# A change to a kernel

A Trainium2 kernel in Tile. Each change is traced through the code before it is run; then its result is given, and at the end why.

## The inputs

From the reference program:

~~~python
D_MODEL = 1024
BATCH = 1
SEQ = 2048
DEPTH = 1
N_MIXERS = 2
N_MEM = 256
MEM_HEADS = 4
MEM_HD = 64
SB_HEADS = 12
SB_HD = 64
SB_BLOCK = 128
HG_HEADS = 6
HG_DK = 128
HG_DV = 128
HG_CHUNK = 64
D_FF = 4 * D_MODEL
D_MIX = SB_HEADS * SB_HD + MEM_HEADS * MEM_HD
SB_PROJ = 3 * SB_HEADS * SB_HD + MEM_HEADS * MEM_HD
HG_PROJ = 2 * HG_HEADS * HG_DK + 2 * HG_HEADS * HG_DV + MEM_HEADS * MEM_HD
N_LAYERS_A = (DEPTH + N_MIXERS - 1) // N_MIXERS
N_LAYERS_B = (DEPTH + N_MIXERS - 2) // N_MIXERS
DN_ALPHA = (2 * DEPTH) ** 0.25
DN_BETA = (8 * DEPTH) ** -0.25
LN_EPS = 1e-5
RMS_EPS = 1e-6
kernel_name = "hybrid_stickbreak_hgrn2_memxattn_deepnorm"
_drawn_inputs = setup_inputs
def setup_inputs(seed: int = 0) -> dict:
    key = jax.random.key(seed)
    ks = jax.random.split(key, 16)
    d_hg = HG_HEADS * HG_DK
    nrm = jax.random.normal
    return {
        "x": nrm(ks[0], (BATCH, SEQ, D_MODEL), jnp.float32),
        "mem": nrm(ks[1], (BATCH, N_MEM, D_MODEL), jnp.float32),
        "w_in_sb": nrm(ks[2], (N_LAYERS_A, D_MODEL, SB_PROJ), jnp.float32) * D_MODEL ** -0.5,
        "w_in_hg": nrm(ks[3], (N_LAYERS_B, D_MODEL, HG_PROJ), jnp.float32) * D_MODEL ** -0.5,
        "w_mem_kv": nrm(ks[4], (DEPTH, D_MODEL, 2 * MEM_HEADS * MEM_HD), jnp.float32) * D_MODEL ** -0.5,
        "lower_bounds": 1.0 + 0.1 * nrm(ks[5], (DEPTH, d_hg), jnp.float32),
        "hg_norm_g": 1.0 + 0.05 * nrm(ks[6], (N_LAYERS_B, HG_HEADS * HG_DV), jnp.float32),
        "w_out": nrm(ks[7], (DEPTH, D_MIX, D_MODEL), jnp.float32) * (D_MIX ** -0.5 * DN_BETA),
        "ln_mix_g": 1.0 + 0.05 * nrm(ks[8], (DEPTH, D_MODEL), jnp.float32),
        "ln_mix_b": 0.02 * nrm(ks[9], (DEPTH, D_MODEL), jnp.float32),
        "w_up": nrm(ks[10], (DEPTH, D_MODEL, D_FF), jnp.float32) * D_MODEL ** -0.5,
        "w_down": nrm(ks[11], (DEPTH, D_FF, D_MODEL), jnp.float32) * (D_FF ** -0.5 * DN_BETA),
        "ln_ffn_g": 1.0 + 0.05 * nrm(ks[12], (DEPTH, D_MODEL), jnp.float32),
        "ln_ffn_b": 0.02 * nrm(ks[13], (DEPTH, D_MODEL), jnp.float32),
    }
def setup_inputs(seed=0):
    import zlib
    import numpy as np
    out = dict(_drawn_inputs(seed))
    spreads = {}
    factors = {'ln_mix_b': 2.728, 'ln_ffn_b': 2.755}
    for name, (base, spread) in spreads.items():
        noise = np.random.default_rng([zlib.crc32(name.encode()), seed]).standard_normal(out[name].shape)
        drawn = base * np.exp(spread * noise) if base else spread * noise
        out[name] = __import__('jax').numpy.asarray(drawn.astype(out[name].dtype))
    for name, factor in factors.items():
        out[name] = (out[name] * factor).astype(out[name].dtype)
    return out
~~~

## The kernel

This version passes the check below. Parts that the changes do not touch are left out, as marked.

~~~python
import math
from contextlib import ExitStack, nullcontext
import concourse.bass as bass
import concourse.tile as tile
from concourse import mybir
from concourse.masks import make_identity
from concourse._compat import with_exitstack
F32 = mybir.dt.float32
F16 = mybir.dt.float16
BF16 = mybir.dt.bfloat16
AF = mybir.ActivationFunctionType
ALU = mybir.AluOpType
AX = mybir.AxisListType
P = 128
C = 512
HD = 64
ALPHA = 2.0 ** 0.25
EPS = 1e-5
SX = 2.0 ** 5
SW = 2.0 ** 11
SP = 2.0 ** 14
SH = 2.0 ** 2
SD = 2.0 ** 12
ISQ = 1.0 / SW
SCORE = HD ** -0.5 / (SX * SX)
ISSUE = mybir.DependencyInfo(mybir.DependencyClass.NoSync, mybir.DependencyReason.DATA)
MASKED = -(2.0 ** 66)
@with_exitstack
def trunk_layer(ctx: ExitStack, tc: tile.TileContext, x, mem, w_in, w_kv, w_out,
                g1, b1, w_up, w_down, g2, b2, out):
    nc = tc.nc
    V, A, G, T = nc.vector, nc.scalar, nc.gpsimd, nc.tensor
    S, D = x.shape
    KT = D // P
    NM = mem.shape[0]
    NMB = NM // P
    MF = w_kv.shape[1] // 2
    SBW = (w_in.shape[1] - MF) // 3
    NP = SBW // P
    MP = MF // P
    NKO = w_out.shape[0] // P
    FF = w_up.shape[1]
    NF = FF // P
    NT = S // P
    NC = S // C
    TB = C // P
    NH = D // C
    HB = KT // 2
    sb = ctx.enter_context(tc.tile_pool(name="sb", bufs=1))
    banks = ExitStack()
    pools = {}
    def open_banks(**bufs):
        banks.close()
# ... lines 54 to 67 stand in the diff
        return pools["ps"].tile([P, C], F32, tag=tag, name=name, bufs=pools["bufs"][tag])
    free_banks = [("pj",)]
    bank_i = [0]
    def pst_any(name):
        bank_i[0] += 1
        return pst(free_banks[0][bank_i[0] % len(free_banks[0])], name)
    idf = sb.tile([P, P], F32, name="idf")
    make_identity(nc, idf)
    idb = sb.tile([P, P], BF16, name="idb")
    make_identity(nc, idb)
    mask = sb.tile([P, P], BF16, name="mask")
    G.memset(mask, MASKED)
    G.affine_select(out=mask, in_=mask, pattern=[[1, P]], compare_op=ALU.is_ge, fill=0.0,
# ... lines 81 to 90 stand in the diff
            V.tensor_copy(w[:, 0, :], src)
            G.tensor_tensor(w[:, 1, :], src, w[:, 0, :], ALU.subtract)
        else:
            A.activation(w[:, 0, :], src, AF.Copy, scale=scale)
            V.scalar_tensor_tensor(w[:, 1, :], src, scale, w[:, 0, :], ALU.mult, ALU.subtract)
# ... lines 96 to 126 stand in the diff
            V.scalar_tensor_tensor(lo, src, scale, hi, ALU.mult, ALU.subtract)
    xT = {}
    def make_xT(store, src_tiles, c, nm):
        for h in range(2):
            for j in range(2):
                t = sbt("X", [P, HB, C], F16, f"{nm}{j}{c}_{h}")
# ... lines 133 to 139 stand in the diff
    def xs(store, c, j, k, sl=slice(0, C)):
        return store[c, j, k][:, sl]
    PASSES = ((0, 0), (0, 1), (1, 0))
    def stack_pairs(dst_a, dst_b, t):
        nc.sync.dma_start(dst_a[0:HD], t[0:HD, 0, :])
        nc.sync.dma_start(dst_a[HD:P], t[0:HD, 1, :])
        nc.sync.dma_start(dst_b[0:HD], t[HD:P, 0, :])
        nc.sync.dma_start(dst_b[HD:P], t[HD:P, 1, :])
    mT = []
    kvm = []
    def mem_load():
        kvm.append(sbt("g", [P, 2, 2 * MP * NM], F16, "kvm"))
        memt = []
        for m in range(NMB):
            t = sbt("st", [P, D], F32, f"mem{m}")
            nc.sync.dma_start(t, mem[m * P:(m + 1) * P, :])
# ... lines 156 to 162 stand in the diff
                                memt[m][:, (2 * k2 + kk) * P:(2 * k2 + kk + 1) * P], idf)
            ptv = pt.rearrange("p (k m) -> p k m", m=NM)
            split_ps(mT[0][:, 2 * k2:2 * k2 + 2, :], mT[1][:, 2 * k2:2 * k2 + 2, :], ptv, SX)
    def km():
        return kvm[0][:, 0].rearrange("p (h m) -> p h m", m=NM)
# ... lines 168 to 173 stand in the diff
            for a, b in PASSES:
                T.matmul(pp[:, :NM], lhsT=wt[:, a, k, :], rhs=mT[b][:, k, :], start=n == 0, stop=n == 3 * KT - 1)
                n += 1
        t = sbt("tt", [P, 2, C], F16, f"kmt{hp}")
# ... lines 178 to 183 stand in the diff
            for k in range(KT):
                for a, b in PASSES:
                    T.matmul(pp[:, m * P:(m + 1) * P], lhsT=mT[b][:, k, m * P:(m + 1) * P], rhs=wt[:, a, k, :],
                             start=n == 0, stop=n == 3 * KT - 1)
                    n += 1
# ... lines 189 to 191 left out
    kv_work += [(mem_values, hp, MF + hp * P, f"wvm{hp}") for hp in range(MP)]
    def load_x(c):
        xtile = []
        for i in range(c * TB, (c + 1) * TB):
            t = sbt("g", [P, D], F32, f"x{i}")
# ... lines 197 to 271 stand in the diff
                    for h in range(2):
                        for j in range(2):
                            T.matmul(z[:, h * NM:(h + 1) * NM], lhsT=q[:, 2 * h + j, i * P:(i + 1) * P],
                                     rhs=km()[:, 2 * hp + h, :], start=j == 0, stop=j == 1)
                    zv = z.rearrange("p (h m) -> p h m", h=2)
                    mx = sb.tile([P, 2], F32, name="mx", bufs=4)
                    V.tensor_reduce(mx, zv, axis=AX.X, op=ALU.max)
                    nmx = sb.tile([P, 2], F32, name="nmx", bufs=4)
                    V.tensor_scalar(nmx, mx, -SCORE, None, ALU.mult)
                    e = sbt("et", [P, C], F32, f"em{hp}_{c}_{i}")
                    sm = sb.tile([P, 2], F32, name="sm", bufs=4)
                    for h in range(2):
                        A.activation(e[:, h * NM:(h + 1) * NM], zv[:, h, :], AF.Exp, bias=nmx[:, h:h + 1],
                                     scale=SCORE, accum_out=sm[:, h:h + 1])
                    rs = sb.tile([P, 2], F32, name="rs", bufs=4)
                    V.reciprocal(rs, sm)
# ... lines 288 to 294 stand in the diff
                            lambda h, j: pT[:, :, 2 * (h * NMB + m) + j, :], 0, m == 0, m == NMB - 1)
# ... lines 296 to 371 stand in the diff
            for n in range(NH):
                gb[nm, n] = tiles[n][k]
                nc.sync.dma_start(gb[nm, n], t[n * C:(n + 1) * C].rearrange("(o d) -> o d", o=1).broadcast_to([P, C]))
    def ln_stats(mv, r, name):
        st = sb.tile([P, NH, 6], F32, name="lnst", bufs=3)
        for n in range(NH):
            V.bn_stats(st[:, n, :], r[:, n * C:(n + 1) * C])
        V.bn_aggr(mv, st)
    def ln_rstd(mv, n, eps):
        ve = sb.tile([P, TB], F32, name="lnve", bufs=4)[:, :n]
        V.tensor_scalar(ve, mv[:, :, 1], eps, None, ALU.add)
        sd = sb.tile([P, TB], F32, name="lnsd", bufs=4)[:, :n]
        A.activation(sd, ve, AF.Sqrt)
        rs = sb.tile([P, TB], F32, name="lnrs", bufs=4)[:, :n]
        V.reciprocal(rs, sd)
        t = sb.tile([P, TB], F32, name="lnt", bufs=4)[:, :n]
        V.tensor_tensor(t, rs, rs, ALU.mult)
        V.tensor_tensor(t, t, ve, ALU.mult)
        V.tensor_scalar(t, t, -0.5, 1.5, ALU.mult, ALU.add)
        V.tensor_tensor(rs, rs, t, ALU.mult)
        return rs
    def ln_apply(r, mean, rstd, late):
        nb = sb.tile([P, 1], F32, name="lnnb", bufs=4)
        V.tensor_scalar(nb, mean, rstd, -1.0, ALU.mult, ALU.mult)
        A.activation(r, r, AF.Identity, bias=nb, scale=rstd)
        for n in range(NH):
# ... lines 398 to 450 stand in the diff
    A21, B12 = S1, T1
    def split_sb(hi, lo, src, scale):
        with early():
            A.activation(hi, src, AF.Copy, scale=scale)
            V.scalar_tensor_tensor(lo, src, scale, hi, ALU.mult, ALU.subtract)
    def left_operands(half, rows, bank, tiles):
        c0, c1 = 2 * half, 2 * half + 1
        for n, s in enumerate((A11, S2, S1, A12, S3, A22, S4)):
            nm = f"op{half}_{s}"
            if n % 2:
                tiles[s] = sbt("pw", [P, TB, 2 * HB, P], F16, nm)
            else:
                tiles[s] = [sbt("g", [P, TB, HB, P], F16, f"{nm}_{j}") for j in range(2)]
        def put(s, i, src):
            if isinstance(tiles[s], list):
                pt = pst(bank, f"ot{half}_{s}_{i}")
# ... lines 467 to 469 left out
                return
            t = sbt("p2", [P, 2, C], F16, f"ot{half}_{s}_{i}")
            split_sb(t[:, 0], t[:, 1], src, SX)
            with early():
# ... lines 474 to 480 stand in the diff
                V.tensor_tensor(tmp[1], tmp[0], a0[:, :C], ALU.subtract)
            put(S2, i, tmp[1])
            put(S1, i, tmp[0])
            put(A12, i, a0[:, C:])
# ... lines 485 to 495 left out
        def diff(x, y, n):
            t = view(sbt("p2", [P, C], F32, f"t{n}_{name}"))
            G.tensor_tensor(t, x, y, ALU.subtract)
            return t
# ... lines 500 to 504 left out
    def up(half, fp, ops, hl, wr, g, plain):
        nm = f"{half}_{fp}"
# ... lines 507 to 533 left out
        def activate(t, s, src=None):
            A.activation(t, t if src is None else src, AF.Relu, scale=math.sqrt(SH) / (SX * SW))
            if s is not None:
                A.activation(hl[s][:, g, 0, :], t, AF.Square)
            A.activation(t, t, AF.Square)
            if s is not None:
                V.tensor_tensor(hl[s][:, g, 1, :], t, hl[s][:, g, 0, :], ALU.subtract)
# ... lines 541 to 547 stand in the diff
            V.tensor_tensor(s2, s1, h11, ALU.subtract)
            put(S2, s2)
            V.tensor_tensor(h21, h11, h21, ALU.subtract)
            put(S3, h21)
            V.tensor_tensor(h12, h12, s2, ALU.subtract)
            put(S4, h12)
        ba = pst("bk", f"upa{nm}")
# ... lines 555 to 568 stand in the diff
        V.tensor_tensor(u3, bb, u1, ALU.add)
        V.tensor_tensor(u3, bc, u3, ALU.add)
        prod(bb, A22, rt4, False)
        V.tensor_tensor(u1, bb, u1, ALU.add)
# ... lines 573 to 588 left out
    def down(half, n, hl, wr, first, plain):
        c0, c1 = 2 * half, 2 * half + 1
        done = []
        def prod(i, bank, s, r, start):
            m = 0
            for g in range(n):
                for a, b in PASSES:
                    mm = T.matmul(bank, lhsT=hl[s][:, g, a, i * P:(i + 1) * P], rhs=wr[r][:, g, b, :],
                                  start=start and m == 0, stop=m == 3 * n - 1, skip_group_check=not start)
                    if plain and start and m == 0 and len(done) > 3:
                        tc.add_manual_dep(mm.ins, done[-4].ins.name, ISSUE, reason="bank by bank")
                    m += 1
            done.append(mm)
        def add(i, c, h, t, u):
            sl = acc[c * TB + i][:, h * C:(h + 1) * C]
            if first:
                V.scalar_tensor_tensor(sl, sl, ALPHA * SH * SD, t, ALU.mult, ALU.add)
            else:
                V.tensor_tensor(sl, sl, t, ALU.add)
            if u is not None:
                G.tensor_tensor(sl, sl, u, ALU.add)
# ... lines 610 to 619 left out
        for i0 in range(0, TB, 2):
            u1 = {}
# ... lines 622 to 628 left out
            for i in (i0, i0 + 1):
                nm = f"{half}_{i}"
                bb = pst("bk", f"dnb{nm}")
                bc = pst("bk", f"dnc{nm}")
                prod(i, bb, S2, T2, True)
                u2 = sbt("et", [P, C], F32, f"v2_{nm}")
# ... lines 635 to 641 stand in the diff
                add(i, c0, 1, bc, u2)
                prod(i, bb, A22, T4, False)
                add(i, c1, 0, bb, u1[i])
            yield
            yield
    def finish(tbs):
        n = len(tbs)
        mv = sb.tile([P, 2, 2], F32, name="mv2", bufs=3)[:, :n]
        for j, tb in enumerate(tbs):
            ln_stats(mv[:, j, :], acc[tb], f"f{tb}")
        rs = ln_rstd(mv, n, EPS * (SH * SD) ** 2)
        for j, tb in enumerate(tbs):
# ... lines 654 to 658 left out
            for h in range(NH):
                sl = a[:, h * C:(h + 1) * C]
# ... lines 661 to 663 left out
    def fill(units, n):
        while n > 0 and units:
            try:
                next(units[0])
                n -= 1
# ... lines 669 to 738 stand in the diff
            wr = [sbt("g", [P, GROUP, 2, C], F16, f"wr{half}_{f0}_{s}") for s in range(7)]
            last = fps[-1] == NFP - 1
            for g, fp in enumerate(fps):
                up(half, fp, ops, hl, wr, g, last)
# ... lines 743 to 748 left out
            work = down(half, len(fps), hl, wr, f0 == 0, last)
            behind = None
            if last and half + 1 < NC // 2:
                ops = {}
# ... lines 753 to 767 left out
_OUTS = [((1, 2048, 1024), 'float32')]
# ... lines 769 to 775 left out
    arrays, args = {}, []
# ... lines 777 to 780 left out
    for i, (shape, dtype) in enumerate(_OUTS):
# ... lines 782 to 786 left out
    got = tuple(r.results[0][f"out_{i}_dram"] for i in range(len(_OUTS)))
    return got[0]
~~~

## The check

Each version is built for the chip and then run in the instruction-level simulator with its race detector on. The run must end, and the outputs must be finite and agree with the reference within bounds. A version can fail by a data race, a semaphore race, a deadlock, NaN or inf, wrong values, a read of memory that it has not written, or a refusal by the build. The simulator fills memory that was never written with NaN and refuses most reads of bytes that still belong to an earlier tile. Tile gives a tile its slot at its first write; tiles of one tag take their slots in the order in which the code first writes them, while other ready work may be reordered; a deadlock over slots is found when the kernel is built. The race detector takes semaphore waits and drains, with what follows from them, as order. Queue order serves between TensorE's matmuls and transposes, except in the row-tile case below; on another engine it does not order a compute instruction's write after an earlier compute instruction's read, whatever the distance. It also counts as data races, when nothing orders them, two engines on one PSUM bank and 32-partition quadrant, reads included; two matmuls from different row tiles of one tiling mode into one bank and quadrant; and two Pool instructions in which different Q7 cores both read or both write the same 16 partitions, the cores being counted from each operand's start partition. A wait on an engine's compute instruction covers its earlier compute instructions. Most reads of SBUF or PSUM bytes last written under another tensor's name are refused, padding included.

## Change 1, to the kernel above

~~~diff
--- before.py
+++ after.py
@@ -54,14 +54,10 @@
         pools["ps"] = banks.enter_context(tc.tile_pool(name="ps", bufs=1, space=bass.MemoryType.PSUM))
         pools["bufs"] = bufs
     ctx.callback(banks.close)
-    open_banks(z=3, pt=2, av=1, pj=2)
+    open_banks(z=4, pt=1, av=1, pj=2)
     dr = ctx.enter_context(tc.tile_pool(name="dr", bufs=1, space=bass.MemoryType.DRAM))
-    DMA_ROWS = [(h, i) for h in range(2) for i in (0, 1, 2, 3)]
-    DMA_DIAG = [(h, 3) for h in range(2)]
-    DMA_MEM = [0, 1, 2, 3]
-    BY_FIRST = ((), (0, 2, 4, 6))
-    BY_LAST = ((), (0, 2, 4, 6))
-    BUFS = dict(X=16, g=15, st=3, ws=5, et=5, be=3, p2=6, tt=2, pw=3, g2=1)
+    DMA_DIAG = (3,)
+    BUFS = dict(X=16, g=15, st=3, ws=5, et=7, p2=6, tt=2, pw=4)
     def sbt(tag, shape, dt, name):
         return sb.tile(shape, dt, tag=tag, name=name, bufs=BUFS[tag])
     def pst(tag, name):
@@ -81,10 +77,17 @@
                     base=0, channel_multiplier=-1)
     zero = sb.tile([P, 1], F32, name="zero")
     V.memset(zero, 0.0)
-    NCT = 3
-    cts = [sb.tile([P, C], F32, name=f"ct{i}") for i in range(NCT)]
-    ct_i = [0]
     hot = [0]
+    clock = [None]
+    due = {}
+    def later(n, fn):
+        if clock[0] is None:
+            fn()
+        else:
+            due.setdefault(clock[0] + n, []).append(fn)
+    def run(work):
+        for _ in work:
+            pass
     def split_w(w, src, scale, on_pool):
         if on_pool:
             V.tensor_scalar(src, src, scale, None, ALU.mult)
@@ -96,31 +99,27 @@
         return w
     def early():
         return tc.high_priority() if hot[0] else nullcontext()
-    def load_cols(w, c0, name, on_pool=True):
-        s = sbt("st", [P, KT, P], F32, name + "s")
+    W = {}
+    def load_w(key, src, shape, n, tag="ws"):
+        s = sbt("st", shape, F32, f"s{key}")
+        w = sbt(tag, [P, 2, D], F16, f"w{key}")
+        W[key] = w
         with early():
-            nc.sync.dma_start(s, w[:, c0:c0 + P].rearrange("(k p) f -> p k f", p=P))
-            wt = split_w(sbt("ws", [P, 2, D], F16, name), s.rearrange("p k f -> p (k f)"), SW, on_pool)
-        return wt.rearrange("p j (k f) -> p j k f", f=P)
-    trail = []
-    pace = {}
-    def mark(ins, cost):
-        trail.append(((trail[-1][0] if trail else 0.0) + cost, ins))
-    def set_pace(total, lead):
-        pace.clear()
-        if trail and total:
-            pace.update(marks=list(trail), total=total, lead=lead, done=0.0, at=0)
-    def paced(ins, cost):
-        if not pace:
-            return
-        marks = pace["marks"]
-        want = (pace["done"] / pace["total"] - pace["lead"]) * marks[-1][0]
-        pace["done"] += cost
-        if want <= 0:
-            return
-        while pace["at"] + 1 < len(marks) and marks[pace["at"] + 1][0] <= want:
-            pace["at"] += 1
-        tc.add_manual_dep(ins.ins, marks[pace["at"]][1].ins.name, ISSUE, reason="paced")
+            nc.sync.dma_start(s, src)
+        flat = s if len(shape) == 2 else s.rearrange("p k f -> p (k f)")
+        def high():
+            with early():
+                V.tensor_scalar(flat, flat, SW, None, ALU.mult)
+                V.tensor_copy(w[:, 0, :], flat)
+                later(1, low)
+        def low():
+            with early():
+                G.tensor_tensor(w[:, 1, :], flat, w[:, 0, :], ALU.subtract)
+        later(n, high)
+    def load_cols(w, c0, key, n=5):
+        load_w(key, w[:, c0:c0 + P].rearrange("(k p) f -> p k f", p=P), [P, KT, P], n)
+    def cols(key):
+        return W[key].rearrange("p j (k f) -> p j k f", f=P)
     def split_ps(hi, lo, src, scale):
         with early():
             A.activation(hi, src, AF.Copy, scale=scale)
@@ -133,7 +132,7 @@
                 for k in range(HB):
                     store[c, j, h * HB + k] = t[:, k, :]
             for k in range(h * HB, (h + 1) * HB):
-                pt = pst("pt", f"xt{c}_{k}")
+                pt = pst(("pt", "z")[k % 2], f"xt{c}_{k}")
                 for i in range(TB):
                     T.transpose(pt[:, i * P:(i + 1) * P], src_tiles[i][:, k * P:(k + 1) * P], idf)
                 split_ps(store[c, 0, k], store[c, 1, k], pt, SX)
@@ -156,7 +155,7 @@
             memt.append(t)
         mT.extend(sbt("ws", [P, KT, NM], F16, f"mT{j}") for j in range(2))
         for k2 in range(KT // 2):
-            pt = pst("pt", f"mt{k2}")
+            pt = pst(("pt", "z")[k2 % 2], f"mt{k2}")
             for kk in range(2):
                 for m in range(NMB):
                     T.transpose(pt[:, kk * NM + m * P:kk * NM + (m + 1) * P],
@@ -168,6 +167,7 @@
     def vm():
         return kvm[0][:, 1].rearrange("p (m h j f) -> p m h j f", m=NMB, h=MP, j=2)
     def mem_keys(hp, wt):
+        wt = cols(wt)
         pp = pst_any(f"kmp{hp}")
         n = 0
         for k in range(KT):
@@ -178,6 +178,7 @@
         split_ps(t[:, 0, :NM], t[:, 1, :NM], pp[:, :NM], ISQ)
         stack_pairs(km()[:, 2 * hp, :], km()[:, 2 * hp + 1, :], t[:, :, :NM])
     def mem_values(hp, wt):
+        wt = cols(wt)
         pp = pst_any(f"vmp{hp}")
         for m in range(NMB):
             n = 0
@@ -197,75 +198,71 @@
             nc.sync.dma_start(t, x[i * P:(i + 1) * P, :])
             xtile.append(t)
         make_xT(xT, xtile, c, "xT")
-    def proj_cols(wt, c, name):
-        pp = pst_any(name)
+    def proj_cols(key, c, pp):
+        wt = cols(key)
         n = 0
         for a, b in PASSES:
             for k in range(KT):
-                mm = T.matmul(pp, lhsT=wt[:, a, k, :], rhs=xs(xT, c, b, k), start=n == 0, stop=n == 3 * KT - 1)
-                if k == 0:
-                    paced(mm, KT * C)
+                T.matmul(pp, lhsT=wt[:, a, k, :], rhs=xs(xT, c, b, k), start=n == 0, stop=n == 3 * KT - 1)
                 n += 1
-        return pp
-    def q_chunk(wt, c, name):
-        pp = proj_cols(wt, c, "p" + name)
-        t = sbt("tt", [P, 2, C], F16, "t" + name)
-        split_ps(t[:, 0, :], t[:, 1, :], pp, ISQ)
+                yield C
+    def q_chunk(key, c, name):
+        pp = pst_any("p" + name)
         q = sbt("g", [P, 4, C], F16, name)
-        for h in range(2):
-            for d in range(2):
-                nc.sync.dma_start(q[d * HD:(d + 1) * HD, 2 * h:2 * h + 2, :], t[h * HD:(h + 1) * HD, :, :])
-        return q
+        qq[name] = q
+        yield from proj_cols(key, c, pp)
+        def evict():
+            t = sbt("tt", [P, 2, C], F16, "t" + name)
+            split_ps(t[:, 0, :], t[:, 1, :], pp, ISQ)
+            later(1, lambda: move(t))
+        def move(t):
+            for h in range(2):
+                for d in range(2):
+                    nc.sync.dma_start(q[d * HD:(d + 1) * HD, 2 * h:2 * h + 2, :], t[h * HD:(h + 1) * HD, :, :])
+        later(1, evict)
     mix = [dr.tile([TB, P, NKO, 2, P], F16, name=f"mix{c}") for c in range(NC)]
     def store_mix(av, c, ko, name, end=None):
         t = sbt("p2", [P, TB, 2, P], F16, name)
         avv = av.rearrange("p (t n) -> p t n", n=P)
-        with tc.high_priority():
-            if end is None:
-                split_ps(t[:, :, 0, :], t[:, :, 1, :], avv, 1.0 / SP)
-            else:
-                o = sbt("be", [P, TB, P], F32, "o" + name)
-                V.scalar_tensor_tensor(o, avv, 1.0 / SP, end[:, :, None].broadcast_to([P, TB, P]), ALU.mult, ALU.add)
-                A.activation(t[:, :, 0, :], o, AF.Copy)
-                G.tensor_tensor(t[:, :, 1, :], o, t[:, :, 0, :], ALU.subtract)
-        nc.sync.dma_start(mix[c][:, :, ko, :, :].rearrange("t p j n -> p t j n"), t)
-    rows_done = [0]
-    rows_by = [BY_FIRST]
-    def weights_T(dst, w, name, by_dma):
+        def store():
+            nc.sync.dma_start(mix[c][:, :, ko, :, :].rearrange("t p j n -> p t j n"), t)
+        if end is None:
+            split_ps(t[:, :, 0, :], t[:, :, 1, :], avv, 1.0 / SP)
+            store()
+            return
+        o = sbt("et", [P, TB, P], F32, "o" + name)
+        V.scalar_tensor_tensor(o, avv, 1.0 / SP, end[:, :, None].broadcast_to([P, TB, P]), ALU.mult, ALU.add)
+        def high():
+            A.activation(t[:, :, 0, :], o, AF.Copy)
+            G.tensor_tensor(t[:, :, 1, :], o, t[:, :, 0, :], ALU.subtract)
+            later(1, store)
+        later(1, high)
+    def weights_T(dst, w, name, by_dma, low=None):
         n = w.shape[1] // P
+        src = w.rearrange("p (n s) -> p n s", s=P)
         if by_dma:
             t = sbt("p2", [P, 2 * TB, P], F16, name)
-            src = w.rearrange("p (n s) -> p n s", s=P)
-            to = t
-        else:
-            pt = pst("pt", "p" + name)
-            for i in range(n):
-                mark(T.transpose(pt[:, i * P:(i + 1) * P], w[:, i * P:(i + 1) * P], idf), 2 * P)
-            src = pt.rearrange("p (n s) -> p n s", s=P)[:, :n, :]
-            to = dst
-        hi, lo = to[:, 0:2 * n:2, :], to[:, 1:2 * n:2, :]
-        if by_dma:
-            r = rows_done[0] % 8
-            rows_done[0] += 1
-            if r in rows_by[0][0]:
-                V.tensor_copy(hi, src)
-            else:
-                A.activation(hi, src, AF.Copy)
-            (G if r in rows_by[0][1] else V).tensor_tensor(lo, src, hi, ALU.subtract)
-        else:
-            split_ps(hi, lo, src, 1.0)
-        if by_dma:
+            hi, lo = t[:, 0:2 * n:2, :], t[:, 1:2 * n:2, :]
+            A.activation(hi, src, AF.Copy)
+            (low or V).tensor_tensor(lo, src, hi, ALU.subtract)
             nc.sync.dma_start(dst[:, :2 * n, :], t[:, :2 * n, :].rearrange("p n s -> p (n s)"), transpose=True)
+            return
+        pt = pst("pt", "p" + name)
+        for i in range(n):
+            T.transpose(pt[:, i * P:(i + 1) * P], w[:, i * P:(i + 1) * P], idf)
+        ptv = pt.rearrange("p (n s) -> p n s", s=P)[:, :n, :]
+        later(1, lambda: split_ps(dst[:, 0:2 * n:2, :], dst[:, 1:2 * n:2, :], ptv, 1.0))
     def av_step(av, vv, pT, i0, first, last):
         for n, (a, b) in enumerate(PASSES):
             for h in range(2):
-                mark(T.matmul(av[h * HD:(h + 1) * HD, i0 * P:].rearrange("p (t n) -> p t n", n=P), lhsT=vv(h, a),
-                              rhs=pT(h, b)[:, i0:, :], start=first and n == 0, stop=last and n == 2), (C - i0 * P) / 2)
+                T.matmul(av[h * HD:(h + 1) * HD, i0 * P:].rearrange("p (t n) -> p t n", n=P), lhsT=vv(h, a),
+                         rhs=pT(h, b)[:, i0:, :], start=first and n == 0, stop=last and n == 2)
     def mem_attend():
         for hp in range(MP):
-            wt = load_cols(w_in, 3 * SBW + hp * P, f"wqm{hp}")
+            load_cols(w_in, 3 * SBW + hp * P, f"qm{hp}")
             for c in range(NC):
-                q = q_chunk(wt, c, f"qm{hp}_{c}")
+                run(q_chunk(f"qm{hp}", c, f"qm{hp}_{c}"))
+                q = qq[f"qm{hp}_{c}"]
                 pT = sbt("pw", [P, TB, 2 * TB, P], F16, f"pm{hp}_{c}")
                 for i in range(TB):
                     z = pst("z", f"zm{hp}_{c}_{i}")
@@ -288,7 +285,7 @@
                     for h in range(2):
                         V.tensor_scalar(e[:, h * NM:(h + 1) * NM], e[:, h * NM:(h + 1) * NM], rs[:, h:h + 1], SP,
                                         ALU.mult, ALU.mult)
-                    weights_T(pT[:, i], e[:, :C], f"w{hp}_{c}_{i}", i in DMA_MEM)
+                    weights_T(pT[:, i], e[:, :C], f"w{hp}_{c}_{i}", True)
                 av = pst("av", f"avm{hp}_{c}")
                 for m in range(NMB):
                     av_step(av, lambda h, j: vm()[:, m, hp, j, h * HD:(h + 1) * HD],
@@ -296,76 +293,150 @@
                 store_mix(av, c, NP + hp, f"mm{hp}_{c}")
                 yield
     kk, qq, vv, vend = {}, {}, {}, {}
-    def proj_v(p):
-        w = load_cols(w_in, 2 * SBW + p * P, f"wv{p}")
-        ends = sb.tile([P, NC * TB], F32, name="vend", bufs=3)
-        for c in range(NC):
-            if c % 2 == 0:
-                vv[p, c // 2] = sbt("g", [P, 2, 2, TB, P], F16, f"v{p}_{c}")
-            pp = proj_cols(w, c, f"vp{p}_{c}")
-            d = sbt("be", [P, C], F32, f"vd{p}_{c}")
-            ve = vend[p, c] = ends[:, c * TB:(c + 1) * TB]
-            with early():
-                V.tensor_scalar(ve, pp[:, P - 1::P], ISQ, None, ALU.mult)
-                A.activation(d, pp, AF.Copy)
-                t = sbt("tt", [P, 2, C], F16, f"vt{p}_{c}")
-                df = sbt("et", [P, C], F32, f"ve{p}_{c}")
-                V.tensor_tensor(df[:, 1:], d[:, :C - 1], d[:, 1:], ALU.subtract)
-                if c:
-                    V.scalar_tensor_tensor(df[:, 0:1], vend[p, c - 1][:, TB - 1:TB], SW, d[:, 0:1], ALU.mult, ALU.subtract)
-                else:
-                    V.tensor_scalar(df[:, 0:1], d[:, 0:1], -1.0, None, ALU.mult)
-                A.activation(t[:, 0, :], df, AF.Copy, scale=ISQ)
-                V.scalar_tensor_tensor(t[:, 1, :], df, ISQ, t[:, 0, :], ALU.mult, ALU.subtract)
-                nc.sync.dma_start(vv[p, c // 2][:, c % 2].rearrange("p j t n -> p (j t) n"),
-                                  t.rearrange("p j c -> p (j c)"), transpose=True)
-            yield
-    def proj_qk(p):
-        wk = load_cols(w_in, SBW + p * P, f"wk{p}")
-        wq = load_cols(w_in, p * P, f"wq{p}")
-        kk[p] = [sbt("g", [P, S], F16, f"k{p}_{h}") for h in range(2)]
-        for c in range(NC):
-            pp = proj_cols(wk, c, f"kp{p}_{c}")
+    def proj_v(p, c):
+        if c == 0:
+            vend[p] = sb.tile([P, NC * TB], F32, name="vend", bufs=3)
+        if c % 2 == 0:
+            vv[p, c // 2] = sbt("g", [P, 2, 2, TB, P], F16, f"v{p}_{c}")
+        ends, to = vend[p], vv[p, c // 2][:, c % 2]
+        pp = pst_any(f"vp{p}_{c}")
+        yield from proj_cols(f"v{p}", c, pp)
+        d = sbt("et", [P, C], F32, f"vd{p}_{c}")
+        df = sbt("et", [P, C], F32, f"ve{p}_{c}")
+        def copy():
+            A.activation(d, pp, AF.Copy)
+            V.tensor_scalar(ends[:, c * TB:(c + 1) * TB], pp[:, P - 1::P], ISQ, None, ALU.mult)
+            later(1, diff)
+        def diff():
+            V.tensor_tensor(df[:, 1:], d[:, :C - 1], d[:, 1:], ALU.subtract)
+            if c:
+                V.scalar_tensor_tensor(df[:, 0:1], ends[:, c * TB - 1:c * TB], SW, d[:, 0:1], ALU.mult, ALU.subtract)
+            else:
+                V.tensor_scalar(df[:, 0:1], d[:, 0:1], -1.0, None, ALU.mult)
+            later(1, high)
+        def high():
+            t = sbt("tt", [P, 2, C], F16, f"vt{p}_{c}")
+            A.activation(t[:, 0, :], df, AF.Copy, scale=ISQ)
+            later(1, lambda: low(t))
+        def low(t):
+            V.scalar_tensor_tensor(t[:, 1, :], df, ISQ, t[:, 0, :], ALU.mult, ALU.subtract)
+            nc.sync.dma_start(to.rearrange("p j t n -> p (j t) n"), t.rearrange("p j c -> p (j c)"), transpose=True)
+        later(1, copy)
+    def proj_k(p, c):
+        if c == 0:
+            kk[p] = [sbt("g", [P, S], F16, f"k{p}_{h}") for h in range(2)]
+        pp = pst_any(f"kp{p}_{c}")
+        yield from proj_cols(f"k{p}", c, pp)
+        def evict():
             t = sbt("tt", [P, 2, C], F16, f"kt{p}_{c}")
             split_ps(t[:, 0, :], t[:, 1, :], pp, ISQ)
-            stack_pairs(kk[p][0][:, c * C:(c + 1) * C], kk[p][1][:, c * C:(c + 1) * C], t)
-            yield
-            qq[p, c] = q_chunk(wq, c, f"q{p}_{c}")
-            yield
-    def attend(p, c):
-        av = pst("av", f"av{p}_{c}")
-        carry = None
-        for pc in range(c, -1, -1):
-            diag = pc == c
-            pT = [sbt("pw", [P, TB, 2 * TB, P], F16, f"w{p}_{c}_{pc}_{h}") for h in range(2)]
-            came, carry = carry, sb.tile([P, 2 * TB], F32, name="carry", bufs=3)
-            for h in range(2):
-                for i in range(TB):
-                    W = (i + 1) * P if diag else C
-                    nm = f"{p}_{c}_{pc}_{i}_{h}"
-                    z = pst("z", "z" + nm)
-                    for j in range(2):
-                        mark(T.matmul(z[:, :W], lhsT=qq[p, c][:, 2 * h + j, i * P:(i + 1) * P],
-                                      rhs=kk[p][h][:, pc * C:pc * C + W], start=j == 0,
-                                      stop=j == 1 and not diag), W)
-                    if diag:
-                        T.matmul(z[:, W - P:W], lhsT=idb, rhs=mask, start=False, stop=True)
-                    ct = cts[ct_i[0] % NCT]
-                    ct_i[0] += 1
-                    A.activation(ct[:, :W], z[:, :W], AF.Sigmoid, scale=-SCORE)
-                    et = sbt("et", [P, C], F32, "e" + nm)
-                    init = SP if diag else came[:, h * TB + i:h * TB + i + 1]
-                    V.tensor_tensor_scan(et[:, W - 1::-1], ct[:, W - 1::-1],
-                                         zero[:, 0:1].broadcast_to([P, W]), init, ALU.mult, ALU.add)
-                    if pc > 0:
-                        G.tensor_copy(carry[:, h * TB + i:h * TB + i + 1], et[:, 0:1])
-                    weights_T(pT[h][:, i], et[:, :W], "t" + nm,
-                              (h, i) in (DMA_DIAG if diag else DMA_ROWS))
-            for sblk in range(TB):
-                vt = vv[p, pc // 2]
-                av_step(av, lambda h, j: vt[:, pc % 2, j, sblk, h * HD:(h + 1) * HD], lambda h, j: pT[h][:, :, 2 * sblk + j, :],
-                        sblk if diag else 0, diag and sblk == 0, pc == 0 and sblk == TB - 1)
-        store_mix(av, c, p, f"m{p}_{c}", vend[p, c])
+            later(1, lambda: stack_pairs(kk[p][0][:, c * C:(c + 1) * C], kk[p][1][:, c * C:(c + 1) * C], t))
+        later(1, evict)
+    def proj_q(p, c):
+        yield from q_chunk(f"q{p}", c, f"q{p}_{c}")
+    class Score:
+        def __init__(self, p, c, pc, h, i):
+            self.p, self.c, self.pc, self.h, self.i = p, c, pc, h, i
+            self.diag = pc == c
+            self.W = (i + 1) * P if self.diag else C
+            self.name = f"{p}_{c}_{pc}_{i}_{h}"
+    def score(t):
+        t.z = pst("z", "z" + t.name)
+        for j in range(2):
+            T.matmul(t.z[:, :t.W], lhsT=qq[f"q{t.p}_{t.c}"][:, 2 * t.h + j, t.i * P:(t.i + 1) * P],
+                     rhs=kk[t.p][t.h][:, t.pc * C:t.pc * C + t.W], start=j == 0, stop=j == 1 and not t.diag)
+        if t.diag:
+            T.matmul(t.z[:, t.W - P:t.W], lhsT=idb, rhs=mask, start=False, stop=True)
+    def stay(t):
+        A.activation(t.z[:, :t.W], t.z[:, :t.W], AF.Sigmoid, scale=-SCORE)
+    carries = {}
+    def scan(t):
+        at = t.h * TB + t.i
+        if at == 0:
+            carries[t.p, t.c, t.pc] = sb.tile([P, 2 * TB], F32, name="carry", bufs=3)
+        t.e = sbt("et", [P, C], F32, "e" + t.name)
+        init = SP if t.diag else carries[t.p, t.c, t.pc + 1][:, at:at + 1]
+        V.tensor_tensor_scan(t.e[:, t.W - 1::-1], t.z[:, t.W - 1::-1], zero[:, 0:1].broadcast_to([P, t.W]), init,
+                             ALU.mult, ALU.add)
+        if t.pc > 0:
+            V.tensor_copy(carries[t.p, t.c, t.pc][:, at:at + 1], t.e[:, 0:1])
+    weights = {}
+    def spread(t):
+        key = t.p, t.c, t.pc, t.h
+        if t.i == 0:
+            weights[key] = sbt("pw", [P, TB, 2 * TB, P], F16, f"w{t.p}_{t.c}_{t.pc}_{t.h}")
+        weights_T(weights[key][:, t.i], t.e[:, :t.W], "t" + t.name, not t.diag or t.i in DMA_DIAG, G)
+    sums = {}
+    def gather(p, c, pc, sblk):
+        if pc == c and sblk == 0:
+            sums[p, c] = pst("av", f"av{p}_{c}")
+        vt = vv[p, pc // 2]
+        av_step(sums[p, c], lambda h, j: vt[:, pc % 2, j, sblk, h * HD:(h + 1) * HD],
+                lambda h, j: weights[p, c, pc, h][:, :, 2 * sblk + j, :],
+                sblk if pc == c else 0, pc == c and sblk == 0, pc == 0 and sblk == TB - 1)
+        if pc == 0 and sblk == TB - 1:
+            later(2, lambda: store_mix(sums[p, c], c, p, f"m{p}_{c}", vend[p][:, c * TB:(c + 1) * TB]))
+    AHEAD = 2
+    BEHIND = 3
+    def attention(blocks, plan):
+        tiles = [Score(p, c, pc, h, i) for p, c in blocks for pc in range(c, -1, -1) for h in range(2)
+                 for i in range(TB)]
+        first = nc.cur_bb.bb.instructions[-1] if nc.cur_bb.bb.instructions else None
+        bounds, at = [], 0
+        for p, c in blocks:
+            bounds.append((at, at + (c + 1) * 2 * TB))
+            at = bounds[-1][1]
+        work, spent, total, block = None, 0, 0, -1
+        N = len(tiles)
+        for n in range(-AHEAD, N + BEHIND + 4):
+            clock[0] = n
+            if 0 <= n < N and block + 1 < len(blocks) and n == bounds[block + 1][0]:
+                if work is not None:
+                    run(work)
+                block += 1
+                end, units = plan.get(blocks[block], (1.0, []))
+                total, spent = sum(k for k, _ in units), 0
+                weight = [t.W for t in tiles[bounds[block][0]:bounds[block][1]]]
+                full = sum(weight) * end
+                work = (cost for _, u in units for cost in u())
+            for fn in due.pop(n, []):
+                fn()
+            if n + AHEAD < N:
+                score(tiles[n + AHEAD])
+            if 0 <= n + 1 < N:
+                stay(tiles[n + 1])
+            if 0 <= n < N:
+                scan(tiles[n])
+            if 0 <= n - 1 < N:
+                t = tiles[n - 1]
+                spread(t)
+                if t.h == 1 and t.i == TB - 1:
+                    for sblk in range(TB):
+                        later(BEHIND + sblk // 2, lambda t=t, sblk=sblk: gather(t.p, t.c, t.pc, sblk))
+            if work is not None:
+                so_far = sum(weight[:n + 1 - bounds[block][0]]) if n < N else full
+                while spent < total * min(1.0, so_far / full):
+                    cost = next(work, None)
+                    if cost is None:
+                        spent = total
+                        break
+                    spent += cost
+        n += 1
+        while due:
+            clock[0] = n
+            for fn in due.pop(n, []):
+                fn()
+            n += 1
+        clock[0] = None
+        ins = nc.cur_bb.bb.instructions
+        last = {}
+        on = first is None
+        for i in ins:
+            if on and i.engine in ENGINES:
+                if i.engine in last:
+                    tc.add_manual_dep(i, last[i.engine].name, ISSUE, reason="in order")
+                last[i.engine] = i
+            on = on or i is first
     gb = {}
     def load_gb(g, b, tiles):
         for nm, t, k in (("g", g, 0), ("b", b, 1)):
@@ -398,53 +469,53 @@
             sl = r[:, n * C:(n + 1) * C]
             G.tensor_tensor(sl, sl, gb["g", n], ALU.mult)
             (G if late > n else V).tensor_tensor(sl, sl, gb["b", n], ALU.add)
-    wo = []
-    def load_wout():
-        for k in range(NKO):
-            s = sbt("st", [P, D], F32, f"wo{k}s")
-            nc.sync.dma_start(s, w_out[k * P:(k + 1) * P, :])
-            w = sbt("X", [P, 2, D], F16, f"wo{k}")
-            wo.append(split_w(w, s, SW, True))
     acc = {}
     x1 = dr.tile([NT, P, D], F32, name="x1")
+    mixed = {}
+    moments = {}
     def out_proj_load(tb):
         c, i = divmod(tb, TB)
         mt = sbt("ws", [P, NKO, 2, P], F16, f"mx{tb}")
         nc.sync.dma_start(mt, mix[c][i])
+        mixed[tb] = mt
         acc[tb] = sbt("X" if tb < NT // 2 else "g", [P, D], F32, f"acc{tb}")
         nc.sync.dma_start(acc[tb], x[tb * P:(tb + 1) * P, :])
-        return mt
-    def out_proj(c, loaded=None):
-        mv = sb.tile([P, TB, 2], F32, name="mv", bufs=2)
-        for i in range(TB):
-            tb = c * TB + i
-            mt = loaded[i] if loaded else out_proj_load(tb)
-            a = acc[tb]
-            for n in range(NH):
-                pp = pst_any(f"op{tb}_{n}")
-                m = 0
-                for ka, kb in PASSES:
-                    for k in range(NKO):
-                        mm = T.matmul(pp, lhsT=mt[:, k, ka, :], rhs=wo[k][:, kb, n * C:(n + 1) * C],
-                                      start=m == 0, stop=m == 3 * NKO - 1)
-                        if k == 0:
-                            paced(mm, NKO * C)
-                        m += 1
-                sl = a[:, n * C:(n + 1) * C]
-                with early():
-                    V.scalar_tensor_tensor(sl, sl, ALPHA * SX * SW, pp, ALU.mult, ALU.add)
-            ln_stats(mv[:, i, :], a, f"s{tb}")
-            yield
-        rs = ln_rstd(mv, TB, EPS * (SX * SW) ** 2)
-        for i in range(TB):
-            tb = c * TB + i
-            ln_apply(acc[tb], mv[:, i, 0:1], rs[:, i:i + 1], 0)
-            if tb >= NT // 2:
-                nc.sync.dma_start(x1[tb], acc[tb])
+    def out_proj(tb, n):
+        c, i = divmod(tb, TB)
+        mt, a = mixed[tb], acc[tb]
+        pp = pst_any(f"op{tb}_{n}")
+        m = 0
+        for ka, kb in PASSES:
+            for k in range(NKO):
+                T.matmul(pp, lhsT=mt[:, k, ka, :], rhs=W[f"o{k}"][:, kb, n * C:(n + 1) * C],
+                         start=m == 0, stop=m == 3 * NKO - 1)
+                m += 1
+                yield C
+        def add():
+            sl = a[:, n * C:(n + 1) * C]
+            with early():
+                V.scalar_tensor_tensor(sl, sl, ALPHA * SX * SW, pp, ALU.mult, ALU.add)
+            if n == NH - 1:
+                later(1, stats)
+        def stats():
+            if i == 0:
+                moments[c] = sb.tile([P, TB, 2], F32, name="mv", bufs=2)
+            ln_stats(moments[c][:, i, :], a, f"s{tb}")
+            if i == TB - 1:
+                later(1, norm)
+        def norm():
+            rs = ln_rstd(moments[c], TB, EPS * (SX * SW) ** 2)
+            for j in range(TB):
+                later(1 + 2 * j, lambda j=j: apply(j, rs))
+        def apply(j, rs):
+            t = c * TB + j
+            ln_apply(acc[t], moments[c][:, j, 0:1], rs[:, j:j + 1], 0)
+            if t >= NT // 2:
+                nc.sync.dma_start(x1[t], acc[t])
+        later(1, add)
     GROUP = 2
     LEAD = 0.1
     SINGLE = 2
-    LEAD2 = -0.1
     NFP = FF // (2 * P)
     A11, A12, A22, S1, S2, S3, S4 = range(7)
     B11, B21, B22, T1, T2, T3, T4 = range(7)
@@ -474,7 +545,7 @@
                 nc.sync.dma_start(tiles[s][:, i], t.rearrange("p j c -> p (j c)"), transpose=True)
         for i in range(TB):
             a0, a1 = rows(c0, i), rows(c1, i)
-            tmp = [sbt(tag, [P, C], F32, f"os{half}_{i}_{n}") for n, tag in enumerate(("be", "et", "be", "et"))]
+            tmp = [sbt(tag, [P, C], F32, f"os{half}_{i}_{n}") for n, tag in enumerate(("et",) * 4)]
             put(A11, i, a0[:, :C])
             with early():
                 V.tensor_tensor(tmp[0], a1[:, :C], a1[:, C:], ALU.add)
@@ -541,7 +612,7 @@
         def put(s, t):
             split_sb(hl[s][:, g, 0, :], hl[s][:, g, 1, :], t, 1.0)
         def sums(h11, h12, h21, h22):
-            s1 = sbt("be", [P, C], F32, f"s1_{nm}")
+            s1 = sbt("et", [P, C], F32, f"s1_{nm}")
             V.tensor_tensor(s1, h21, h22, ALU.add)
             put(S1, s1)
             s2 = sbt("et", [P, C], F32, f"s2_{nm}")
@@ -555,14 +626,14 @@
         bb = pst("bk", f"upb{nm}")
         bc = pst("bk", f"upc{nm}")
         prod(ba, A11, r11, True)
-        u1 = sbt("be", [P, C], F32, f"u1_{nm}")
+        u1 = sbt("et", [P, C], F32, f"u1_{nm}")
         A.activation(u1, ba, AF.Copy)
         prod(bb, S2, rt2, True)
         u2 = sbt("et", [P, C], F32, f"u2_{nm}")
         V.tensor_tensor(u2, bb, u1, ALU.add)
         prod(bc, S1, rt1, True)
         prod(ba, A12, r21, False)
-        h11 = sbt("be", [P, C], F32, f"r_{nm}")
+        h11 = sbt("et", [P, C], F32, f"r_{nm}")
         activate(h11, A11, ba)
         prod(bb, S3, rt3, False)
         u3 = sbt("et", [P, C], F32, f"u3_{nm}")
@@ -635,7 +706,7 @@
                 V.tensor_tensor(u2, bb, u1[i], ALU.add)
                 prod(i, bc, S1, T1, True)
                 prod(i, bb, S3, T3, False)
-                u3 = sbt("be", [P, C], F32, f"v3_{nm}")
+                u3 = sbt("et", [P, C], F32, f"v3_{nm}")
                 V.tensor_tensor(u3, bb, u1[i], ALU.add)
                 add(i, c1, 1, bc, u3)
                 prod(i, bc, S4, B22, False)
@@ -669,70 +740,115 @@
             except StopIteration:
                 units.pop(0)
     UNIT = 3 * KT * C
-    last = [NP - 2, NP - 1]
-    DQ = 1
-    LEAD1 = 0.3
-    gens = {f"q{p}": proj_qk(p) for p in range(NP)}
-    gens.update({f"v{p}": proj_v(p) for p in range(NP)})
-    gens["mem"] = mem_attend()
-    MEM0 = (3, 2, 1, 1)
-    MEM1 = (0, 0, 0, 1)
-    PLAN = ((("v1", 4), ("q1", 8)), (("v2", 4), ("q2", 8)), (("v3", 4), ("q3", 8)),
-            (("v4", 4), ("v5", 4), ("q4", 2 * DQ), ("q5", 2 * DQ)))
-    def go_along(plan, lead):
-        hot[0] = 1
-        set_pace(sum(n for k, n in plan) * UNIT, lead)
-        for k, n in plan:
-            fill([gens[k]], n)
-        pace.clear()
-        hot[0] = 0
+    ENGINES = {e.engine for e in (V, A, G, T, nc.sync)}
+    def unit(fn, *args):
+        return UNIT, lambda: fn(*args)
+    def once(fn, *args):
+        def go():
+            fn(*args)
+            return iter(())
+        return 0, go
+    def qkv_load(p, what):
+        return once(load_cols, w_in, {"q": 0, "k": SBW, "v": 2 * SBW}[what] + p * P, f"{what}{p}")
+    def out_load(k):
+        return once(load_w, f"o{k}", w_out[k * P:(k + 1) * P, :], [P, D], 5, "X")
+    def out_units(tbs):
+        units = []
+        for tb in tbs:
+            units += [once(out_proj_load, tb), unit(out_proj, tb - 1, 0), unit(out_proj, tb - 1, 1)]
+        return units
     mem_load()
     for c in range(NC):
         if c < len(kv_work):
             fn, hp, c0, nm = kv_work[c]
-            fn(hp, load_cols(w_kv, c0, nm))
+            load_cols(w_kv, c0, nm)
+            fn(hp, nm)
         load_x(c)
+    for k, what in enumerate("vkq"):
+        load_cols(w_in, (2 * SBW, SBW, 0)[k], f"{what}0")
+    members = mem_attend()
+    for c in range(NC):
+        for fn in (proj_v, proj_k, proj_q):
+            run(fn(0, c))
+        for _ in range(2):
+            next(members, None)
+    for what in "vkq":
+        load_cols(w_in, {"q": 0, "k": SBW, "v": 2 * SBW}[what] + P, f"{what}1")
+    blocks = [(p, c) for p in range(NP - 2) for c in range(NC)]
+    blocks += [(p, c) for c in range(NC) for p in (NP - 2, NP - 1)]
+    plan = {}
     for p in range(NP - 2):
-        trail.clear()
-        for c in range(NC):
-            if p == 0:
-                fill([gens["v0"]], 1)
-                fill([gens["q0"]], 2)
-                fill([gens["mem"]], MEM0[c])
-            attend(p, c)
-            if p == 0:
-                fill([gens["mem"]], MEM1[c])
-        go_along(PLAN[p], LEAD)
-    gbt = [sbt("ws", [P, D], F32, f"gb1_{n}") for n in range(NH)]
-    load_gb(g1, b1, [(t[:, :C], t[:, C:]) for t in gbt])
-    load_wout()
-    rows_by[0] = BY_LAST
-    trail.clear()
-    for c in range(NC):
-        if c >= DQ:
-            go_along([(f"q{p}", 2) for p in last], LEAD1)
-        for p in last:
-            attend(p, c)
+        if p < NP - 3:
+            units = [unit(proj_v, p + 1, c) for c in range(NC)]
+            units += [unit(fn, p + 1, c) for c in range(NC) for fn in (proj_k, proj_q)]
+            if p < NP - 4:
+                loads = [qkv_load(p + 2, w) for w in "vkq"]
+            else:
+                loads = [qkv_load(p + 2, "v"), qkv_load(p + 3, "v")]
+        else:
+            units = [unit(proj_v, q, c) for q in (p + 1, p + 2) for c in range(NC)]
+            units += [unit(fn, q, 0) for q in (p + 1, p + 2) for fn in (proj_k, proj_q)]
+            loads = []
+            units[4:4] = [qkv_load(p + 1, "k"), qkv_load(p + 1, "q")]
+            units[8:8] = [qkv_load(p + 2, "k"), qkv_load(p + 2, "q")]
+        units += loads
+        at = 0
+        for c, n in zip(range(NC), (1, 3, 4, 4)):
+            take, got = [], 0
+            while units and (got < n or units[0][0] == 0):
+                got += units[0][0] > 0
+                take.append(units.pop(0))
+            plan[p, c] = (1.0 if c < NC - 1 else 0.8, take)
+    a, b = NP - 2, NP - 1
+    def kq(p, c):
+        return [unit(fn, p, c) for fn in (proj_k, proj_q)]
+    def gamma():
+        gbt = [sbt("ws", [P, D], F32, f"gb1_{n}") for n in range(NH)]
+        load_gb(g1, b1, [(t[:, :C], t[:, C:]) for t in gbt])
+    outs = {c: [[once(out_proj_load, tb), unit(out_proj, tb, 0), unit(out_proj, tb, 1)]
+                for tb in range(c * TB, (c + 1) * TB)] for c in range(NC - 1)}
+    flat = []
+    for c in range(NC - 1):
+        for load, u0, u1 in outs[c]:
+            flat.append([load, u0, u1])
+    seq = []
+    for j, (load, u0, u1) in enumerate(flat):
+        ahead = [flat[j + 1][0]] if j + 1 < len(flat) else []
+        seq += ([load] if j == 0 else []) + ahead + [u0, u1]
+    def take(n):
+        got, out = 0, []
+        while seq and (got < n or seq[0][0] == 0):
+            got += seq[0][0] > 0
+            out.append(seq.pop(0))
+        return out
+    plan[a, 0] = (0.7, kq(a, 1))
+    plan[b, 0] = (0.7, kq(b, 1) + [out_load(k) for k in range(4)])
+    plan[a, 1] = (0.8, kq(a, 2) + [out_load(k) for k in range(4, 8)])
+    plan[b, 1] = (0.8, kq(b, 2) + [once(gamma)] + take(1))
+    plan[a, 2] = (0.8, kq(a, 3) + take(3))
+    plan[b, 2] = (0.8, kq(b, 3) + take(4))
+    plan[a, 3] = (1.0, take(8))
+    plan[b, 3] = (0.9, take(8))
+    attention(blocks, plan)
+    ops = {}
     hot[0] = 1
-    set_pace((NC - 1) * TB * NH * 3 * NKO * C, LEAD2)
-    for c in range(NC - 1):
-        fill([out_proj(c)], 99)
-    pace.clear()
-    loaded = [out_proj_load((NC - 1) * TB + i) for i in range(TB)]
-    ops = {}
+    for i in range(TB):
+        out_proj_load((NC - 1) * TB + i)
     fill([left_operands(0, lambda c, i: acc[c * TB + i], "pt", ops)], 99)
     hot[0] = 0
     free_banks[0] = ("pj", "z")
-    fill([out_proj(NC - 1, loaded)], 99)
+    for i in range(TB):
+        for n in range(NH):
+            run(out_proj((NC - 1) * TB + i, n))
     open_banks(bk=8)
-    gtt = sbt("g2", [P, C], F32, "gb2")
+    gbs = sbt("pw", [P, 4, C], F32, "gb2")
     def x1_rows(c, i):
         t = sbt("st", [P, D], F32, f"xr{c}_{i}")
         nc.sync.dma_start(t, x1[c * TB + i])
         return t
     for half in range(NC // 2):
         if half == 0:
-            load_gb(g2, b2, [(cts[0][:, :C], cts[1][:, :C]), (cts[2][:, :C], gtt)])
+            load_gb(g2, b2, [(gbs[:, 0], gbs[:, 1]), (gbs[:, 2], gbs[:, 3])])
         for f0 in range(0, NFP, GROUP):
             fps = range(f0, min(f0 + GROUP, NFP))
             hl = [sbt("X", [P, GROUP, 2, C], F16, f"hl{half}_{f0}_{s}") for s in range(7)]
~~~

### Trace

1. Hunks in order.
- PSUM pool: z 3→4, pt 2→1, av 1, pj 2. SBUF tags: et 5→7, pw 3→4, be and g2 dropped. The cts tiles are dropped.
- `later`/`due`/`clock` defer emission. `load_w` loads into "st" now, then writes the "ws" or "X" tile `n` steps later.
- `make_xT` and `mem_load` alternate pt and z.
- Projections become generators whose evictions are deferred.
- `attend` becomes score/stay/scan/spread/gather, with the sigmoid written in place in PSUM.
- `attention` emits all blocks and then chains every engine's instructions with "in order" edges.
- Output projection is split into units, with W_out in `W["o{k}"]` under tag X.
- be becomes et in the FFN, and gb2 moves to pw.
- The tail builds `plan`.

2. Space. PSUM: 4+1+1+2 = 8 banks, as 3+2+1+2 was. SBUF: et +4 KiB, pw +8, be −6, g2 −2, cts −6, so −2 KiB against the passing kernel. Space closes.

3. Operands. `A.activation(t.z[:, :t.W], t.z[:, :t.W], AF.Sigmoid...)` reads and writes fp32 PSUM from ScalarE. The Trainium skill's PSUM page allows 4-byte writes from ScalarE. The scan has one PSUM tensor (z) and one SBUF tensor (zero), within the limit of one PSUM tensor input for VectorE. Pool touches only `t.e` and p2 tiles, no PSUM. Legal.

4. Names and first writes. `W[key]` is set at load and written in `high`/`low`. Does a projection read it before that? v1, k1 and q1 are loaded with the clock at None, so at once. v2, k2, q2 are issued at the end of block (0,3) and written 5 and 6 steps later. The first read of v2 is in block (1,0), of 8 tiles. Its unit begins at step 0 of that block, and the loads are emitted either by that boundary's `run(work)` or just before it. Would `proj_v(2,·)` be there? plan[1,0] holds `proj_v(p+1=2, 0)`, whose matmuls would be emitted at steps 0 to 4 and read `W["v2"]` before `high` at step 5 writes it in program order.

5. Checking step 4. For p=0 the units are v1 ×4, then k1/q1 ×4, then loads of v2, k2, q2. plan[0,3] takes k1_2, q1_2, k1_3, q1_3 and the three zero-cost loads, with end 0.8. `work = (cost for _, u in units for cost in u())` yields nothing for a zero-cost unit. `while spent < total * min(...)` stops once spent equals total = 4 UNIT, which is exactly the sum of the yields. The loads are therefore not reached inside the block. They run in `run(work)` at the next boundary, step m = 80, and `high` lands at step 85.

6. Consequence. In step 80, after that `run(work)`, `work` is plan[1,0] = one unit, `proj_v(2,0)`, full = sum(weight)·1.0. The weights of block (1,0) are 128, 256, 384, 512 twice, sum 2560. At n=80, so_far/full = 128/2560 = 0.05, so 0.05·24 = 1.2 and 2 matmuls are emitted. They read `wt[:, a, k, :]` of "v2" at steps 80 to 84, while the first write is emitted at step 85. Tile tracks dependences in emission order, so these reads precede any write of that tile: by step 84 so_far is 128+256+384+512+128 = 1408 of 2560, about 14 of 24 matmuls. If the build accepts a read of an unwritten tile, that is a read of bytes that still belong to an earlier tile; a tile also gets its slot only at its first write.

7. Is `end` of 0.8 able to rescue the loads? With c=3, `plan[p, c] = (1.0 if c < NC - 1 else 0.8, take)`. After so_far passes 0.8, the loop condition is spent < total, false at equality. All costs are C = 512 and UNIT = 3·KT·C = 24·512, so spent lands exactly on total. Does the generator resume past the last yield? Only a further `next` does that, and `run(work)` is the only caller left. The finding of step 6 stands as printed: block (1,0) reads v2 ahead of its write.

8. Slots of "st" under the in-order chain. plan[b,0] = `kq(b, 1) + [out_load(k) for k in range(4)]`. By the same argument the four loads run together at the boundary step m into (4,1). st has 3 slots, so the fourth DMA on sync needs `so0` released, which needs `low` at step m+6, after `high` at m+5 on V.

Step m also emits, later on sync, the transpose for tile m−1 (the i=3 diagonal tile of (5,0)). The gather at step m+3 reads that tile's weights. `spread` at m+3 emits PE transposes after that gather, and their `split_ps` on V at m+4 precedes `high` at m+5. The chain is: sync waits on V, V on TensorE, TensorE on a DMA queued behind the blocked one. The "in order" edges fix each engine to this order, so this is a cycle.

9. Slots of "ws". At `once(gamma)` in plan[b,1], k4, q4, k5, q5 are still to be read by `kq(a, 3)` and `kq(b, 3)`. gb1_0 takes the fifth slot; gb1_1, mx0 and mx1 find none. `out_proj(0,0)` in the same plan needs mx0, and its matmuls precede `proj_k(4,3)` on TensorE by the chain. mx0 follows gb1_1 in tag order, and gb1_1 waits for a release by `kq(a,3)`. This is a second, independent cycle. In the kernel before, wk4, wq4, wk5, wq5 and two gbt tiles also made six, but the engines were free to issue later work while gb1_1 waited, and mx tiles came after the last blocks.

10. Remaining tags. X: o0–o3 take the slots of xT chunk 0 and o4–o7 those of chunk 1; acc0–7 take chunks 2 and 3, emitted after `kq(·,2)` and `kq(·,3)`. 16 fit. g during p=0, c=3: v0 2, k0 2, q0_3 1, v1 2, k1 2, q1 4 = 13 of 15. pw: two of the old chunk plus one of the new before the gather ends, within 4. These close.

11. Which is met first. Slot assignment happens when the kernel is built, so the cycles of steps 8 and 9 stop the build before any simulated read. Step 6's read comes earlier in emission; whether tracing itself refuses an unwritten tile is not shown. If it does not, a read with no writer before it waits for no write, and the slot cycle is found in scheduling. If the identity test `on = on or i is first` failed to match, the chain would be absent and step 6 would decide. The two slot cycles do not depend on timing once the chain is in place. The forecast is a deadlock at build, with the early read as second.

Verdict before the run: it deadlocks (chance of passing: 4 in 100).

### Result

The version deadlocked.

~~~text
DeadlockException: Deadlock detected!
Tile so3_8987 (needed by I-8989, InstDMACopy from kernel.py::108) is waiting for a slot of tag 'st' of pool 'sb' (bufs=3); all of that tag's slots are held by so0_8978, so1_8981, so2_8984.
If the tiles on a line above must be live at the same time, raise bufs= for their tag or give some of them another tag.
  line 900, in kernel: with _tile.TileContext(nc, schedule_with_timeline_sim=True) as tc:
~~~

## Trying a fix

Step 8 found this: so3's DMA waits on tag st's three slots, held by so0, so1 and so2. The patch spreads the loads, drains units inside their block (also step 6, and the last out_proj, whose add is never emitted), and moves gamma past the projections (step 9).

~~~diff
--- before.py
+++ after.py
@@ -416,5 +416,5 @@
             if work is not None:
                 so_far = sum(weight[:n + 1 - bounds[block][0]]) if n < N else full
-                while spent < total * min(1.0, so_far / full):
+                while spent <= total * min(1.0, so_far / full):
                     cost = next(work, None)
                     if cost is None:
@@ -822,10 +822,10 @@
             out.append(seq.pop(0))
         return out
-    plan[a, 0] = (0.7, kq(a, 1))
-    plan[b, 0] = (0.7, kq(b, 1) + [out_load(k) for k in range(4)])
-    plan[a, 1] = (0.8, kq(a, 2) + [out_load(k) for k in range(4, 8)])
-    plan[b, 1] = (0.8, kq(b, 2) + [once(gamma)] + take(1))
-    plan[a, 2] = (0.8, kq(a, 3) + take(3))
-    plan[b, 2] = (0.8, kq(b, 3) + take(4))
+    plan[a, 0] = (0.7, kq(a, 1) + [out_load(k) for k in range(2)])
+    plan[b, 0] = (0.7, kq(b, 1) + [out_load(k) for k in range(2, 5)])
+    plan[a, 1] = (0.8, kq(a, 2) + [out_load(k) for k in range(5, 8)])
+    plan[b, 1] = (0.8, kq(b, 2) + kq(a, 3))
+    plan[a, 2] = (0.8, kq(b, 3) + [once(gamma)] + take(3))
+    plan[b, 2] = (0.8, take(5))
     plan[a, 3] = (1.0, take(8))
     plan[b, 3] = (0.9, take(8))
~~~

Loads of two, three and three tiles fall at steps 6, 14 and 29 from block (4,0), each batch released six steps later, within st=3. Block (0,3) issues v2 at its step 26, so both halves are written by step 32. In ws, gb1 takes two slots and, while `attention` runs, mx at most two still to be read; g peaks at 15 of 15. The 24 output units still add up. The risk left is the FFN, where et now carries be's tiles on seven slots. Chance of passing: 66 in 100.

The patched version passed the check.

The run confirms that the kernel builds and its values agree; the patched version was not run on a chip. The patch cures the fault: the loads no longer exceed the slots, the "in order" edges stay, and `<=` lets the last unit of a block reach its end, where its eviction is scheduled, inside that block. It gives up starting output projection in block (5,1). No run tested the spread of the loads, the `<=` or the gamma move alone. Three `qkv_load` units issued together still fill "st" exactly.

## Why change 1 failed

The rule, from the code and the message: with every engine chained in emission order, a tile's release must be reachable without anything queued behind the DMA that waits for its slot.

Before the change, `load_wout` ran before the last blocks without these edges, and `split_w` followed each DMA directly. No load's release was put off by steps behind other work.

On a chip. The build stops while the instructions are being ordered, so no program exists and nothing reaches a chip.

The trace in hindsight. Step 8 decided it, and the message bears it out.

Step 3 is false in "Pool touches only `t.e` and p2 tiles": `low` in `load_w` also runs on Pool, on "st" tiles and on "ws" or X tiles, and `store_mix` gives it an "et" tile. Its conclusion, no PSUM, holds.

Step 7 names `run(work)` as the only caller left, but in the failing version that call is made only when a further block begins. After block (5,3) there is none, so the end of `out_proj(11, 1)` is not reached.

Steps 6 and 9 were not run alone. The patched version lacks both: `<=` issues the loads of v2 inside block (0,3), and gamma and the first mx tile follow `kq(b, 3)`.

To carry over. When engines are chained in emission order and a load's consumers are deferred by some steps, count against `bufs` how many loads of one tag are issued before the first of them is released, including zero-cost units left for the block boundary. Where the count is larger, the release must not need anything queued behind the DMA that waits.
